# A change to a kernel

A Trainium2 kernel in raw Bass. Each change is traced through the code before it is run; then its result is given, and at the end why.

## The inputs

From the reference program:

~~~python
D_MODEL = 1024
BATCH = 1
SEQ = 1024
DEPTH = 1
CHUNK = 64
D_MIX = D_MODEL
ATT_HEADS = 8
ATT_KV_HEADS = 2
ATT_GROUP = ATT_HEADS // ATT_KV_HEADS
ATT_HEAD_DIM = 64
WINDOW = 128
WINDOW_CHUNKS = WINDOW // CHUNK
ML_HEADS = 4
ML_QK_DIM = 64
ML_V_DIM = 128
ML_CONV = 4
ML_F_BIAS_LO = 3.0
ML_F_BIAS_HI = 6.0
FFN_DIM = 2816
FFN_CONV = 3
EPS = 1e-6
ATT_Q_W = ATT_HEADS * ATT_HEAD_DIM
ATT_KV_W = ATT_KV_HEADS * ATT_HEAD_DIM
ML_QK_W = ML_HEADS * ML_QK_DIM
ML_V_W = ML_HEADS * ML_V_DIM
SPLIT_WIDTHS = (ATT_Q_W, ATT_KV_W, ATT_KV_W, ML_QK_W, ML_QK_W, ML_V_W, ML_V_W, ML_HEADS, ML_HEADS)
IN_W = ATT_Q_W + 2 * ATT_KV_W + 2 * ML_QK_W + 2 * ML_V_W + 2 * ML_HEADS
F_GATE_OFF = IN_W - ML_HEADS
kernel_name = 'hymba_swa_sink_mlstm_convffn'
_drawn_inputs = setup_inputs
def setup_inputs(seed: int = 0) -> dict:
    key = jax.random.key(seed)
    ks = jax.random.split(key, 16)
    f32 = jnp.float32
    def nrm(k, shape, scale):
        return jax.random.normal(k, shape, f32) * scale
    b_in = nrm(ks[3], (DEPTH, IN_W), 0.02)
    b_in = b_in.at[:, F_GATE_OFF:].add(jnp.linspace(ML_F_BIAS_LO, ML_F_BIAS_HI, ML_HEADS, dtype=f32))
    return {
        'x': nrm(ks[0], (BATCH, SEQ, D_MODEL), 1.0),
        'norm1_g': 1.0 + nrm(ks[1], (DEPTH, D_MODEL), 0.02),
        'w_in': nrm(ks[2], (DEPTH, D_MODEL, IN_W), D_MODEL ** -0.5),
        'b_in': b_in,
        'w_qk_conv': nrm(ks[4], (DEPTH, ML_CONV, 2 * ML_QK_W), ML_CONV ** -0.5),
        'b_qk_conv': nrm(ks[5], (DEPTH, 2 * ML_QK_W), 0.02),
        'attn_sinks': nrm(ks[6], (DEPTH, ATT_HEADS), 0.5),
        'g_att_out': 1.0 + nrm(ks[7], (DEPTH, ATT_Q_W), 0.02),
        'g_ml_out': 1.0 + nrm(ks[8], (DEPTH, ML_V_W), 0.02),
        'w_out': nrm(ks[9], (DEPTH, D_MIX, D_MODEL), D_MIX ** -0.5),
        'norm2_g': 1.0 + nrm(ks[10], (DEPTH, D_MODEL), 0.02),
        'w_up': nrm(ks[11], (DEPTH, D_MODEL, 2 * FFN_DIM), D_MODEL ** -0.5),
        'w_ffn_conv': nrm(ks[12], (DEPTH, FFN_CONV, 2 * FFN_DIM), FFN_CONV ** -0.5),
        'b_ffn_conv': nrm(ks[13], (DEPTH, 2 * FFN_DIM), 0.02),
        'w_down': nrm(ks[14], (DEPTH, FFN_DIM, D_MODEL), FFN_DIM ** -0.5),
        'final_g': 1.0 + nrm(ks[15], (D_MODEL,), 0.02),
    }
def setup_inputs(seed=0):
    import zlib
    import numpy as np
    out = dict(_drawn_inputs(seed))
    spreads = {}
    factors = {'b_qk_conv': 4.654,
     'attn_sinks': 8.0,
     'g_att_out': 5.317,
     'g_ml_out': 5.47,
     'norm2_g': 5.164,
     'b_ffn_conv': 5.125,
     'final_g': 2.866}
    for name, (base, spread) in spreads.items():
        noise = np.random.default_rng([zlib.crc32(name.encode()), seed]).standard_normal(out[name].shape)
        drawn = base * np.exp(spread * noise) if base else spread * noise
        out[name] = __import__('jax').numpy.asarray(drawn.astype(out[name].dtype))
    for name, factor in factors.items():
        out[name] = (out[name] * factor).astype(out[name].dtype)
    return out
~~~

## The kernel

This version passes the check below. Parts that the changes do not touch are left out, as marked.

~~~python
from contextlib import ExitStack
import concourse.bass as bass
from concourse import mybir
ALU = mybir.AluOpType
ACT = mybir.ActivationFunctionType
AX_X = mybir.AxisListType.X
F32 = mybir.dt.float32
F32R = mybir.dt.float32r
P = 128
D = 1024
S = 1024
NK = D // P
NT = S // P
# ... lines 14 to 65 left out
def hymba_kernel(nc, x, norm1_g, w_in, b_in, w_qk_conv, b_qk_conv, attn_sinks, g_att_out, g_ml_out,
# ... lines 67 to 75 left out
    with ExitStack() as ctx:
# ... lines 77 to 176 left out
        bank = [pz[0][:, 0:HALF], pz[0][:, HALF:], pz[1][:, 0:HALF], pz[1][:, HALF:]] + [p[:, :] for p in pd]
        names = """table_loaded vec_loaded gain_loaded gain_turned gain_ready small_loaded gate_w_loaded const_made mem_made vec_turned vec_ready
# ... lines 179 to 187 left out
            ml_gate_made ml_v_made ml_k_made ml_p_made ml_state_made ml_den ml_inv ml_divided ml_kept ml_squared ml_ones
# ... lines 189 to 193 left out
            x2_squared x2_mean x2_rooted x2_rstd y_scaled y_made y2_made y_stored""".split()
# ... lines 195 to 206 left out
            return bank[(4 + n) % 8]
        def final_scale(i, half):
            c = slice(half * HALF, (half + 1) * HALF)
            return nc.vector.scalar_tensor_tensor(
                out=y[i][:, c].rearrange("p (c t) -> p c t", c=4), in0=x1(i, half), scalar=rstd[:, i:i + 1],
                in1=final_gb[:, c].rearrange("p (c t) -> p c t", c=4), op0=ALU.mult, op1=ALU.mult)
        def keys(n):
            return (0, CHUNK) if n == 0 else ((n - 1) * CHUNK, 2 * CHUNK)
        def x1(i, half):
            if half == 0:
                return zq[:, 2 * i:2 * i + 2, :, :].rearrange("p n j d -> p (n j d)").rearrange("p (c t) -> p c t", c=4)
            return z[:, MV:MV + 4, i * P:(i + 1) * P]
        def h2(part, k):
            if k < 6:
                return (h2_hi_a, h2_lo_a)[part][:, k, :]
            return h2_b[:, 2 * part + k - 6, :]
        @block.sync
        def _(sp):
            def load_x(tiles):
                for i in tiles:
                    sp.dma_start(x_in[:, i, :], x_d[i * P:(i + 1) * P, :]).then_inc(x_loaded[i], 16)
            load_x(range(NT // 2))
            for b in range(1, ZT + 1):
                j = b - 1
                if b >= 2:
                    sp.wait_ge(s["z_split"], b - 1)
                dst = raw[:, b % 2, :].rearrange("p (k n) -> p k n", k=NK)
                if j < 4:
                    for kv in range(KV_HEADS):
                        c = (j + 4 * kv) * HD
                        sp.dma_start(dst[:, :, kv * HD:(kv + 1) * HD], w_in_d[:, :, c:c + HD])\
                          .then_inc(raw_loaded[b % 2], 16)
                else:
                    sp.dma_start(dst, w_in_d[:, :, j * P:(j + 1) * P]).then_inc(raw_loaded[b % 2], 16)
                if b == 1:
                    load_x(range(NT // 2, NT))
            for k in range(NK):
                if k < 2:
                    sp.wait_ge(s["z_split"], ZT + k)
                else:
                    sp.wait_ge(s["wo_split"], k - 1)
                if k < 4:
                    kv, a = k // 2, k % 2
                    for pp in range(2):
                        r = (kv * 4 + 2 * pp + a) * HD
                        sp.dma_start(raw[pp * HD:(pp + 1) * HD, (k + 1) % 2, :], w_out_d[r:r + HD, :])\
                          .then_inc(wo_loaded[(k + 1) % 2], 16)
                else:
                    r = 512 + (k - 4) * P
                    sp.dma_start(raw[:, (k + 1) % 2, :], w_out_d[r:r + P, :]).then_inc(wo_loaded[(k + 1) % 2], 16)
            for i in range(NT):
                if i < 2:
                    sp.wait_ge(s["ml_squared"], NT)
                else:
                    sp.wait_ge(s["x1_squared"], 2 * (i - 1))
                sp.dma_start(x_again[:, i % 2, :], x_d[i * P:(i + 1) * P, :]).then_inc(x_reloaded[i % 2], 16)
            def up_tile(c):
                return w_up_d[:, :, bass.ds(c * P, P)]
            def load_up(slot, c):
                sp.dma_start(raw[:, slot, :].rearrange("p (k n) -> p k n", k=NK), up_tile(c))\
                  .then_inc(ffn_loaded[slot], 16)
            def load_group(g, last):
                sp.wait_ge(s["ffn_split"], 6 * g + 1)
                load_up(0, 2 * g + 1)
                sp.wait_ge(s["ffn_split"], 6 * g + 2)
                load_up(1, FT + 2 * g + 1)
                for m in range(PAIRS):
                    sp.wait_ge(s["ffn_split"], 6 * g + 3 + m)
                    sp.dma_start(raw[:, m, :], w_down_d[:, bass.ds(2 * g + m, 1), :]).then_inc(ffn_loaded[m], 16)
                if not last:
                    sp.wait_ge(s["ffn_split"], 6 * g + 5)
                    load_up(0, 2 * g + 2)
                    sp.wait_ge(s["ffn_split"], 6 * g + 6)
                    load_up(1, FT + 2 * g + 2)
            sp.wait_ge(s["ml_summed"], NT)
            sp.dma_start(final_gb[:, :], final_g.partition_broadcast(P)).then_inc(s["final_g_loaded"], 16)
            sp.wait_ge(s["wo_split"], NK)
            load_up(0, 0)
            load_up(1, FT)
            with sp.Fori(0, GROUPS - 1) as g:
# ... lines 287 to 302 stand in the diff
            nc.gpsimd.memset(eps[:, :], EPS).then_inc(s["mem_made"], 1)
            nc.gpsimd.memset(one[:, :], 1.0).then_inc(s["mem_made"], 1)
            r = VEC_ROWS
            pool.dma_start(vec_rows[0:NK, 0, :], norm1_g[0, :].rearrange("(n p) -> n p", p=P))\
                .then_inc(s["gain_loaded"], 16)
            pool.dma_start(gate_w[:, :, :], w_in_d[:, :, GATES:GATES + 2 * ML_HEADS]).then_inc(s["gate_w_loaded"], 16)
            pool.wait_ge(s["mem_made"], 1)
            nc.gpsimd.affine_select(out=ident[:, :], in_=ident[:, :], compare_op=ALU.not_equal, fill=1.0,
                                    base=0, pattern=[[-1, P]], channel_multiplier=1).then_inc(s["const_made"], 1)
            nc.gpsimd.memset(raw[:, 0, :], 0.0).then_inc(s["gate_w_cleared"], 1)
            nc.gpsimd.memset(fold[:, :], 0.0).then_inc(s["mem_made"], 1)
            nc.gpsimd.memset(pair_rows[0:ML_HEADS, :, :], 1.0).then_inc(s["mem_made"], 1)
            nc.gpsimd.memset(reset[:, :], 1.0).then_inc(s["mem_made"], 1)
            nc.gpsimd.memset(m_prev[:, :], 0.0).then_inc(s["mem_made"], 1)
            for kv in range(KV_HEADS):
                pool.dma_start(vec_rows[r["b_in"]:r["b_in"] + 4, 0, kv * HD:(kv + 1) * HD],
                               b_in[0, kv * 4 * HD:(kv + 1) * 4 * HD].rearrange("(c d) -> c d", d=HD))\
                    .then_inc(s["vec_loaded"], 16)
            pool.dma_start(vec_rows[r["b_in"] + 4:r["b_in"] + ZT, 0, :], b_in[0, 4 * P:ZT * P].rearrange("(n p) -> n p", p=P))\
                .then_inc(s["vec_loaded"], 16)
            for name, src in (("g2", norm2_g), ("g_ml", g_ml_out), ("b_qk", b_qk_conv),
                              ("b_ffn", b_ffn_conv)):
                rows = src.shape[1] // P
                pool.dma_start(vec_rows[r[name]:r[name] + rows, 0, :], src[0, :].rearrange("(n p) -> n p", p=P))\
                    .then_inc(s["vec_loaded"], 16)
            ga = g_att_out[0, :].rearrange("(v u a d) -> v a u d", v=2, u=2, a=2)
            for kv in range(2):
                pool.dma_start(vec_rows[r["g_att"] + 2 * kv:r["g_att"] + 2 * kv + 2, 0, :]
                               .rearrange("a (u d) -> a u d", u=2), ga[kv]).then_inc(s["vec_loaded"], 16)
            pool.dma_start(vec_rows[r["w_qk"]:r["w_qk"] + 4 * ML_TAPS, 0, :],
                           w_qk_conv[0].rearrange("t (n p) -> (t n) p", p=P)).then_inc(s["vec_loaded"], 16)
            for t in range(FFN_TAPS):
                row = t % 2 * 2 * FT
                pool.dma_start(vec_rows[row:row + 2 * FT, 1 + t // 2, :],
                               w_ffn_conv[0, t, :].rearrange("(n p) -> n p", p=P)).then_inc(s["vec_loaded"], 16)
            for a, col in ((0, 0), (32, ML_HEADS)):
                pool.dma_start(gate_b[a:a + ML_HEADS, :], b_in[0, GATES + col:GATES + col + ML_HEADS]
                               .rearrange("(n a) -> n a", a=1)).then_inc(s["small_loaded"], 16)
            pool.dma_start(sinks[:, :], attn_sinks[0, :].partition_broadcast(P)).then_inc(s["small_loaded"], 16)
            pool.wait_ge(s["mem_made"], 7)
            nc.gpsimd.memset(reset[:, 0:S:P], 0.0).then_inc(s["const_made"], 1)
            for n, off in enumerate((0, 64, -64)):
                if n:
                    pool.wait_ge(s["const_made"], 2 + n)
                nc.gpsimd.affine_select(out=fold[:, :], in_=fold[:, :], compare_op=ALU.not_equal, fill=1.0,
                                        base=off, pattern=[[-1, P]], channel_multiplier=1)\
                    .then_inc(s["const_made"], 1)
            nc.gpsimd.affine_select(out=pair_rows[0:ML_HEADS, :, :].rearrange("h r (e d) -> h r e d", e=2),
                                    in_=pair_rows[0:ML_HEADS, :, :].rearrange("h r (e d) -> h r e d", e=2),
                                    compare_op=ALU.is_equal, fill=0.0, base=0,
                                    pattern=[[-2, 2], [-1, 2], [0, 64]], channel_multiplier=1)\
                .then_inc(s["const_made"], 1)
            pool.wait_ge(s["x_turned"], 16)
            nc.gpsimd.memset(row_a[0:36, :], 0.0).then_inc(s["const_made"], 1)
            nc.gpsimd.memset(row_c[0:ML_HEADS, :], 0.0).then_inc(s["const_made"], 1)
            pool.wait_ge(s["inter_made"], 1)
            pool.dma_start(inter_d, row_c[0:ML_HEADS, :]).then_inc(s["rows_stored"], 16)
            pool.wait_ge(s["row_step"], ROW_NEGMAX)
            pool.dma_start(negmax_d, row_d[0:ML_HEADS, :]).then_inc(s["rows_stored"], 16)
            pool.wait_ge(s["rows_stored"], 32)
            for h in range(ML_HEADS):
                pool.dma_start(decay[:, h, :], negmax_d[h, :].partition_broadcast(P))\
                  .then_inc(s["rows_spread"], 16)
                pool.dma_start(q_inter[(h % 2) * 64:(h % 2) * 64 + 64, h // 2, :],
                             inter_d[h, :].partition_broadcast(64)).then_inc(s["rows_spread"], 16)
            for i in range(NT):
                pool.wait_ge(s["decay_exp"], i + 1)
                d = decay[:, :, i * P:(i + 1) * P]
                nc.gpsimd.affine_select(out=d, in_=d, compare_op=ALU.is_ge, fill=0.0, base=0,
                                        pattern=[[0, ML_HEADS], [1, P]], channel_multiplier=-1)\
                    .then_inc(s["decay_made"], 1)
            for n in range(NC):
                _, kw = keys(n)
                pool.wait_ge(s["att_summed"], 3 * n + 3)
                p = probs[:, n % 2, :, 0:kw]
                nc.gpsimd.tensor_tensor(p, p, inv[:, n % 2, :].unsqueeze(2).to_broadcast([P, 4, kw]), ALU.mult)\
                    .then_inc(s["att_scaled"], 1)
            for i in range(NT):
                pool.wait_ge(s["ml_divided"], 2 * i + 2)
                pool.wait_ge(s["ml_gate_made"], i + 1)
# ... lines 383 to 385 left out
            for i in range(NT - 2):
                pool.wait_ge(s["y_scaled"], i + 1)
                nc.gpsimd.tensor_tensor(y[i][:, HALF:], y[i][:, HALF:], final_gb[:, HALF:], ALU.mult)\
                    .then_inc(s["y2_made"], 1)
# ... lines 390 to 674 left out
        def _(dve):
# ... lines 676 to 834 left out
            def ml_weigh(i):
# ... lines 836 to 843 left out
                last.then_inc(s["ml_p_made"], 1)
# ... lines 845 to 891 left out
                        nc.vector.scalar_tensor_tensor(out=new, in0=state[:, i % 2, r, :],
                                                       scalar=carry[:, r, i:i + 1], in1=add, op0=ALU.mult,
                                                       op1=ALU.add).then_inc(s["ml_state_made"], 1)
            def ml_out(i):
                u = i % 2
                dve.wait_ge(s["ml_summed"], i + 1)
                num = pz[0][:, :].rearrange("p (e c) -> p e c", e=2)[:, :, 0:2 * (ML_V + 1)]\
                    .rearrange("p e (r c) -> p e r c", r=2)
                d4 = den[:, u, :].rearrange("p (e r) -> p e r", e=2)
                nc.vector.scalar_tensor_tensor(out=d4, in0=num[:, :, :, ML_V], scalar=-1.0,
                                               in1=gates_t[:, 1, i, :].rearrange("p (r e) -> p e r", r=2),
                                               op0=ALU.mult, op1=ALU.max).then_inc(s["ml_den"], 1)
                dve.wait_ge(s["ml_den"], 2 * i + 1)
                nc.vector.tensor_tensor(d4, num[:, :, :, ML_V], d4, ALU.max).then_inc(s["ml_den"], 1)
                dve.wait_ge(s["ml_den"], 2 * i + 2)
                nc.vector.reciprocal(inv_den[:, u, :], den[:, u, :]).then_inc(s["ml_inv"], 1)
                dve.wait_ge(s["ml_inv"], i + 1)
                if i >= 2:
                    dve.wait_ge(s["ml_kept"], i - 1)
                for e in range(2):
                    nc.vector.tensor_tensor(ml_t[:, u, e:ML_HEADS:2, :], num[:, e, :, 0:ML_V],
                                            inv_den[:, u, 2 * e:2 * e + 2].unsqueeze(2).to_broadcast([P, 2, ML_V]),
                                            ALU.mult).then_inc(s["ml_divided"], 1)
            def mix_scale(i):
                if i == 0:
                    dve.wait_ge(s["att_rooted"], 1)
                    nc.vector.reciprocal(r_att[:, :], r_att0[:, :])
                dve.wait_ge(s["norm_rooted"], i + 1)
                nc.vector.reciprocal(r_ml[:, i, :], r_ml0[:, i, :]).then_inc(s["norm_made"], 1)
                dve.wait_ge(s["norm_made"], i + 1)
                for n in (2 * i, 2 * i + 1):
                    v = zq[:, n, :, :]
                    nc.vector.tensor_scalar(v, v, r_att[:, n:n + 1], None, ALU.mult)
                v = z[:, MV:MV + 4, i * P:(i + 1) * P]
                nc.vector.tensor_tensor(v, v, r_ml[:, i, :].unsqueeze(2).to_broadcast([P, ML_HEADS, P]), ALU.mult)\
                    .then_inc(s["mix_scaled"], 1)
            def mix_low(i):
                dve.wait_ge(s["mix_hi_made"], i + 1)
                nc.vector.tensor_tensor(mix_lo[i % 2][:, :, :].rearrange("p k t -> p (k t)"), pz[1][:, :],
                                        mix_hi[i % 2][:, :, :].rearrange("p k t -> p (k t)").bitcast(F32),
                                        ALU.subtract).then_inc(s["mix_lo_made"], 1)
            def add_x(i, half):
                if half == 0:
                    dve.wait_ge(x_reloaded[i % 2], 16 * (i // 2 + 1))
                dve.wait_ge(s["out_done"], 2 * i + half + 1)
                nc.vector.tensor_tensor(x1(i, half), x_again[:, i % 2, half * HALF:(half + 1) * HALF]
                                        .rearrange("p (c t) -> p c t", c=4),
                                        bank[4 + (2 * i + half) % 4].rearrange("p (c t) -> p c t", c=4), ALU.add)\
                    .then_inc(s["x1_added"], 1)
            def x1_scale(i):
                dve.wait_ge(s["x1_rooted"], i + 1)
                nc.vector.reciprocal(rstd[:, i:i + 1], root[:, i:i + 1]).then_inc(s["x1_rstd"], 1)
                dve.wait_ge(s["x1_rstd"], i + 1)
                if i:
                    dve.wait_ge(s["h2_turned"], i)
                for half in range(2):
                    last = nc.vector.tensor_scalar(x_hat2[:, half * HALF:(half + 1) * HALF]
                                                   .rearrange("p (c t) -> p c t", c=4), x1(i, half),
                                                   rstd[:, i:i + 1], None, ALU.mult)
                last.then_inc(s["x1_scaled"], 1)
            def h2_low(i):
                dve.wait_ge(s["h2_turned"], i + 1)
                if i:
                    dve.wait_ge(s["h2_lo_made"], i)
                for half in range(2):
                    k = slice(half * 4, half * 4 + 4)
                    last = nc.vector.tensor_tensor(h2_f[:, k, :], h2_bank(i, half).rearrange("p (k t) -> p k t", k=4),
                                                   column("g2", half * 4, 4).unsqueeze(2).to_broadcast([P, 4, P]),
                                                   ALU.mult)
                last.then_inc(s["h2_f_made"], 1)
                dve.wait_ge(s["h2_hi_made"], i + 1)
                t = slice(i * P, (i + 1) * P)
                nc.vector.tensor_tensor(h2_lo_a[:, :, t], h2_f[:, 0:6, :], h2_hi_a[:, :, t].bitcast(F32), ALU.subtract)
                nc.vector.tensor_tensor(h2_b[:, 2:4, t], h2_f[:, 6:8, :], h2_b[:, 0:2, t].bitcast(F32), ALU.subtract)\
                    .then_inc(s["h2_lo_made"], 1)
            def up_low(m):
                dve.wait_ge(s["ffn_hi_made"], m + 1)
                nc.vector.tensor_tensor(w_lo[m][:, :], raw[:, m, :], w_hi[m][:, :].bitcast(F32), ALU.subtract)\
                    .then_inc(s["ffn_split"], 1)
            ml_carry(0)
# ... lines 972 to 986 stand in the diff
                if i + 2 < NT:
                    mix_scale(i + 2)
                add_x(i, 0)
                if i == NT - 1:
                    up_low(0)
                if i >= 1:
                    h2_low(i - 1)
                add_x(i, 1)
                x1_scale(i)
            up_low(1)
            h2_low(NT - 1)
            def group(g, first, last):
                def low(m, dst, hi):
                    dve.wait_ge(s["ffn_hi_made"], 6 * g + m + 1)
                    nc.vector.tensor_tensor(dst, raw[:, m % 2, :], hi.bitcast(F32), ALU.subtract)\
                        .then_inc(s["ffn_split"], 1)
                def taps(m):
                    pair, up = m // 2, m % 2
                    dve.wait_ge(s["conv_first"], 4 * g + m + 1)
                    c = 2 * g + pair + FT * up
                    dst = (conv_g, conv_u)[up][:, pair, :]
                    nc.vector.scalar_tensor_tensor(out=dst[:, 1:], in0=pz[up][:, 0:S - 1],
                                                   scalar=vec[:, bass.ds(c + (VEC_A + 2 * FT), 1)], in1=dst[:, 1:],
                                                   op0=ALU.mult, op1=ALU.add).then_inc(s["conv_tap"], 1)
                    dve.wait_ge(s["conv_tap"], 4 * g + m + 1)
                    nc.vector.scalar_tensor_tensor(out=dst[:, 2:], in0=pz[up][:, 0:S - 2],
                                                   scalar=vec[:, bass.ds(c + VEC_A, 1)], in1=dst[:, 2:],
                                                   op0=ALU.mult, op1=ALU.add).then_inc(s["conv_made"], 1)
                def product(pair):
                    dve.wait_ge(s["silu_made"], 2 * g + pair + 1)
                    dve.wait_ge(s["conv_made"], 4 * g + 2 * pair + 2)
                    nc.vector.tensor_tensor(conv_g[:, pair, :], conv_g[:, pair, :], conv_u[:, pair, :], ALU.mult)\
                        .then_inc(s["prod_made"], 1)
                def act_low(pair):
                    dve.wait_ge(s["act_hi_made"], 2 * g + pair + 1)
                    nc.vector.tensor_tensor(act_lo[:, pair, :], conv_g[:, pair, :], act_hi[:, pair, :].bitcast(F32),
                                            ALU.subtract).then_inc(s["act_split"], 1)
                low(2, w_lo[0][:, :], w_hi[0][:, :])
                taps(0)
                low(3, w_lo[1][:, :], w_hi[1][:, :])
                if not first:
                    adds(g - 1, 0, 1)
                taps(1)
                if not first:
                    adds(g - 1, 1, 6)
                product(0)
                if not first:
                    adds(g - 1, 6, 16)
                act_low(0)
                for m in range(PAIRS):
                    low(4 + m, wd_lo[:, m, :], wd_hi[:, m, :])
                if not last:
                    low(6, w_lo[0][:, :], w_hi[0][:, :])
                taps(2)
                if not last:
                    low(7, w_lo[1][:, :], w_hi[1][:, :])
                taps(3)
                product(1)
                act_low(1)
            def add(g, n):
                dve.wait_ge(s["down_done"], 16 * g + n + 1)
                v = x1(n // 2, n % 2)
                src = last_bank(n) if isinstance(g, int) and g == GROUPS - 1 else bank[4 + n % 4]
                nc.vector.tensor_tensor(v, v, src.rearrange("p (c t) -> p c t", c=4), ALU.add)\
                    .then_inc(s["down_added"], 1)
            def adds(g, a, b):
                for n in range(a, b):
                    add(g, n)
            group(0, True, False)
            with dve.Fori(1, GROUPS - 1) as g:
                group(g, False, False)
            group(GROUPS - 1, False, True)
            dve.wait_ge(s["final_g_loaded"], 16)
            def finish(i):
                dve.wait_ge(s["x2_rooted"], i + 1)
                nc.vector.reciprocal(rstd[:, i:i + 1], root[:, i:i + 1]).then_inc(s["x2_rstd"], 1)
                dve.wait_ge(s["x2_rstd"], i + 1)
                final_scale(i, 0).then_inc(s["y_made"], 1)
                if i >= NT - 2:
                    final_scale(i, 1).then_inc(s["y_made"], 1)
# ... lines 1067 to 1072 left out
        def _(pe):
# ... lines 1074 to 1188 left out
                    ins = mm(bank[7][:, j * HD:(j + 1) * HD], probs_t[0:kw, n % 2, j, :],
                             v[0:kw, kv * HD:(kv + 1) * HD], start=True, stop=True)
                ins.then_inc(s["att_done"], 1)
            def attention(block):
                def beside(half):
                    n = att_step(block, half)
                    if n == -1:
                        turn_values()
                    if 0 <= n < NC:
                        score(n)
                    if 0 <= n - 3 < NC:
                        attend(n - 3)
                    if 0 <= n - 2 < NC:
                        turn_probs(n - 2)
                    if n == 20:
                        ml_score(0)
                return beside
            def ml_score(i):
                t = slice(i * P, (i + 1) * P)
                if i == 0:
                    pe.wait_ge(s["qk_made"], 4)
                    pe.wait_ge(s["z_evac"], ZT)
                else:
                    pe.wait_ge(s["ml_p_made"], i)
                for h in range(ML_HEADS):
                    rows = slice((h % 2) * 64, (h % 2) * 64 + 64)
                    ins = mm(bank[2 + h % 2][:, (h // 2) * P:(h // 2 + 1) * P], z[rows, MK + h // 2, t],
                             z[rows, MQ + h // 2, t], start=True, stop=True)
                ins.then_inc(s["ml_scored"], 1)
                if i:
                    pe.wait_ge(s["ml_k_made"], i)
                for r in range(2):
                    ins = nc.tensor.transpose(bank[4][:, r * P:(r + 1) * P], z[:, MK + r, t], ident[:, :])
                ins.then_inc(s["ml_k_turned"], 1)
                if i:
                    pe.wait_ge(s["ml_v_made"], i)
                for h in range(ML_HEADS):
                    ins = nc.tensor.transpose(bank[5][:, h * P:(h + 1) * P], z[:, MV + h, t], ident[:, :])
                ins.then_inc(s["ml_v_turned"], 1)
            def ml_turn_gate(i):
                if i:
                    pe.wait_ge(s["ml_gate_made"], i)
                else:
                    pe.wait_ge(s["z_evac"], ZT + 1)
                for h in range(ML_HEADS):
                    ins = nc.tensor.transpose(bank[6][:, h * P:(h + 1) * P], z[:, MO + h, i * P:(i + 1) * P],
                                              ident[:, :])
                ins.then_inc(s["ml_o_turned"], 1)
            def ml_state(i):
                pe.wait_ge(s["ml_k_made"], i + 1)
                pe.wait_ge(s["ml_v_made"], i + 1)
                if i:
                    pe.wait_ge(s["ml_state_made"], 2 * i)
                else:
                    pe.wait_ge(s["att_kept"], NC)
                for h in range(ML_HEADS):
                    rows = slice((h % 2) * 64, (h % 2) * 64 + 64)
                    ins = mm(bank[7][rows, (h // 2) * 256:(h // 2) * 256 + ML_V + 1],
                             ml_k[:, i % 2, h * ML_QK:(h + 1) * ML_QK], ml_v[:, i % 2, h, :], start=True, stop=True)
                if i == 0:
                    pe.wait_ge(s["att_squared"], NC)
                    ins = mm(bank[7][:, HALF - NC:], fold[:, :], sq_att[:, :], start=True, stop=True)
                ins.then_inc(s["ml_stated"], 1)
            def ml_sum(i):
                pe.wait_ge(s["ml_p_made"], i + 1)
                pe.wait_ge(s["ml_v_made"], i + 1)
                if i:
                    pe.wait_ge(s["ml_divided"], 2 * i)
                    pe.wait_ge(s["ml_state_made"], 2 * i)
                    pe.wait_ge(s["q_inter_made"], 2)
                for h in range(ML_HEADS):
                    rows = slice((h % 2) * 64, (h % 2) * 64 + 64)
                    c = (h % 2) * HALF + (h // 2) * (ML_V + 1)
                    dst = pz[0][:, c:c + ML_V + 1]
                    ins = mm(dst, ml_p[:, i % 2, h % 2, h // 2, :], ml_v[:, i % 2, h, :], start=True, stop=i == 0)
                    if i:
                        ins = mm(dst, q_inter[rows, h // 2, i * P:(i + 1) * P], state[rows, i % 2, h // 2, :],
                                 start=False, stop=True)
                ins.then_inc(s["ml_summed"], 1)
            def turn_mix(i):
                pe.wait_ge(s["mix_scaled"], i + 1)
                if i:
                    pe.wait_ge(s["mix_lo_made"], i)
                for n in (2 * i, 2 * i + 1):
                    for kv in range(2):
                        dst = pz[1][:, 2 * kv * P:(2 * kv + 2) * P].rearrange("p (a t) -> p a t", a=2)
                        c = (n % 2) * CHUNK
                        nc.tensor.transpose(dst[:, :, c:c + CHUNK],
                                            zq[:, n, 2 * kv:2 * kv + 2, :].rearrange("p j d -> p (j d)"), ident[:, :])
                for h in range(ML_HEADS):
                    ins = nc.tensor.transpose(pz[1][:, (4 + h) * P:(5 + h) * P], z[:, MV + h, i * P:(i + 1) * P],
                                              ident[:, :])
                ins.then_inc(s["mix_turned"], 1)
            def out_project(i, beside):
                u = i % 2
                pe.wait_ge(s["mix_lo_made"], i + 1)
                for half in range(2):
                    n = 2 * i + half
                    if n >= 4:
                        pe.wait_ge(s["x1_added"], n - 3)
                    c = slice(half * HALF, (half + 1) * HALF)
                    for k in range(NK):
                        if half and k == NK // 2:
                            beside()
                        if n == 0:
                            pe.wait_ge(s["wo_split"], k + 1)
                        mm(bank[4 + n % 4], mix_hi[u][:, k, :], wo_hi[:, k, c], start=k == 0, stop=False)
                        mm(bank[4 + n % 4], mix_hi[u][:, k, :], wo_lo[:, k, c], start=False, stop=False)
                        ins = mm(bank[4 + n % 4], mix_lo[u][:, k, :], wo_hi[:, k, c], start=False, stop=k == NK - 1)
                    ins.then_inc(s["out_done"], 1)
            def turn_h2(i):
                pe.wait_ge(s["x1_scaled"], i + 1)
                if i:
                    pe.wait_ge(s["h2_f_made"], i)
                for k in range(NK):
                    ins = nc.tensor.transpose(h2_bank(i, k // 4)[:, k % 4 * P:(k % 4 + 1) * P],
                                              x_hat2[:, k * P:(k + 1) * P], ident[:, :])
                ins.then_inc(s["h2_turned"], 1)
            for b in range(ATT_BLOCK, ZT + 1):
                z_block(b, attention(b))
            ml_state(0)
            for i in range(NT):
                if i + 1 < NT:
                    ml_score(i + 1)
                ml_turn_gate(i)
                if i == NT - 1:
                    turn_mix(0)
                ml_sum(i)
                if i + 2 < NT:
                    ml_state(i + 1)
            for i in range(NT):
                if i + 1 < NT:
                    turn_mix(i + 1)
                def beside():
                    if i:
                        turn_h2(i - 1)
                out_project(i, beside)
            def up(g, m):
                q = (0, 1, 2, 3)[m]
                pe.wait_ge(s["ffn_split"], 6 * g + q + 1)
                pe.wait_ge(s["conv_made"], 4 * g + m - 1)
                u = m % 2
                project(pz[u], w_hi[u], w_lo[u], h2).then_inc(s["up_done"], 1)
            def down_parts(dst, k, n, first, last):
                i, c = n // 2, slice((n % 2) * HALF, (n % 2 + 1) * HALF)
                ah, al = (v[:, k, i * P:(i + 1) * P] for v in (act_hi, act_lo))
                mm(dst, ah, wd_hi[:, k, c], start=first, stop=False)
                mm(dst, ah, wd_lo[:, k, c], start=False, stop=False)
                return mm(dst, al, wd_hi[:, k, c], start=False, stop=last)
            def down(g):
                pe.wait_ge(s["act_split"], 2 * g + 2)
                pe.wait_ge(s["ffn_split"], 6 * g + 6)
                for n in range(2 * NT):
                    if isinstance(g, int) and g == 0:
                        if n >= 4:
                            pe.wait_ge(s["down_added"], n - 3)
                    else:
                        pe.wait_ge(s["down_added"], 16 * g + n - 3)
                    for k in range(PAIRS):
                        ins = down_parts(bank[4 + n % 4], k, n, k == 0, k == PAIRS - 1)
                    ins.then_inc(s["down_done"], 1)
            def down_last(g):
                pe.wait_ge(s["act_split"], 2 * g + 1)
                pe.wait_ge(s["ffn_split"], 6 * g + 5)
                for n in range(8):
                    if n < 4:
# ... lines 1355 to 1407 left out
~~~

## The check

Each version is built for the chip and then run in the instruction-level simulator with its race detector on. The run must end, and the outputs must be finite and agree with the reference within bounds. A version can fail by a data race, a semaphore race, a deadlock, NaN or inf, wrong values, a read of memory that it has not written, or a refusal by the build. The simulator fills memory that was never written with NaN and refuses most reads of bytes that still belong to an earlier tile. The race detector takes semaphore waits and drains, with what follows from them, as order. Queue order serves between TensorE's matmuls and transposes, except in the row-tile case below; on another engine it does not order a compute instruction's write after an earlier compute instruction's read, whatever the distance. It also counts as data races, when nothing orders them, two engines on one PSUM bank and 32-partition quadrant, reads included; two matmuls from different row tiles of one tiling mode into one bank and quadrant; and two Pool instructions in which different Q7 cores both read or both write the same 16 partitions, the cores being counted from each operand's start partition. A wait on an engine's compute instruction covers its earlier compute instructions. Most reads of SBUF or PSUM bytes last written under another tensor's name are refused, padding included.

## Change 1, to the kernel above

~~~diff
--- before.py
+++ after.py
@@ -287,16 +287,19 @@
                 load_group(g, False)
             load_group(GROUPS - 1, True)
             for i in range(NT):
-                if i < NT - 2:
-                    sp.wait_ge(s["y_made"], i + 1)
-                    sp.wait_ge(s["y2_made"], i + 1)
+                if i < NT - 1:
+                    if i < NT - 2:
+                        sp.wait_ge(s["y_made"], i + 1)
+                        sp.wait_ge(s["y2_made"], i + 1)
+                    else:
+                        sp.wait_ge(s["y_made"], i + 2)
                     sp.dma_start(out_d[i * P:(i + 1) * P, :], y[i][:, :]).then_inc(s["y_stored"], 16)
                 else:
                     for half in range(2):
                         c = slice(half * HALF, (half + 1) * HALF)
-                        sp.wait_ge(s["y_made"], NT - 2 + 2 * (i - NT + 2) + half + 1)
+                        sp.wait_ge(s["y_made"], NT + half + 1)
                         sp.dma_start(out_d[i * P:(i + 1) * P, c], y[i][:, c]).then_inc(s["y_stored"], 16)
-            sp.wait_ge(s["y_stored"], 16 * (NT + 2))
+            sp.wait_ge(s["y_stored"], 16 * (NT + 1))
         @block.gpsimd
         def _(pool):
             nc.gpsimd.memset(ident[:, :], 0.0).then_inc(s["mem_made"], 1)
@@ -972,15 +975,14 @@
             for i in range(NT):
                 if i + 1 < NT:
                     ml_weigh(i + 1)
-                if i == NT - 2:
-                    mix_scale(0)
-                    mix_scale(1)
                 if i == NT - 1:
                     mix_low(0)
                 ml_out(i)
                 wo_low(i)
                 if i + 2 < NT:
                     ml_carry(i + 1)
+                if i in (NT - 4, NT - 3):
+                    mix_scale(i - NT + 4)
             for i in range(NT):
                 if i + 1 < NT:
                     mix_low(i + 1)
~~~

### Trace

1. The diff by hunk.
 - Sync queue, output stores: tile `NT-2` (6) becomes one whole-row store instead of two halves. The waits on `y_made` are renumbered, and the final wait drops from `16 * (NT + 2)` to `16 * (NT + 1)`.
 - Vector queue, ML loop: `mix_scale(0)` and `mix_scale(1)` leave the head of trip `NT-2` (6). They go to the ends of trips 4 and 5, and touch `r_att`, `r_ml`, `zq`, the `MV` part of `z`, `norm_made` and `mix_scaled`.

2. Does the store of each tile wait for all writers of `y[i]`? In `finish(i)`, `final_scale(i, 0)` raises `y_made` once for each tile, and `if i >= NT - 2:` adds a second increment for `final_scale(i, 1)`. The running count is therefore 1 to 6 for tiles 0 to 5, 7 and 8 for tile 6, and 9 and 10 for tile 7. For i = 0 the waits are `y_made` 1 and `y2_made` 1. For i = 5 they are 6 and 6, and Pool's `for i in range(NT - 2)` gives exactly six `y2_made`. These trips are unchanged.

3. For i = 6 the new branch is `sp.wait_ge(s["y_made"], i + 2)`, which is 8. That is the second half of tile 6, and it comes after the first half's increment on the same vector queue. A wait on an engine's compute instruction covers its earlier compute instructions, so both halves of `y[6]` have landed. Pool writes only tiles 0 to 5, so leaving out `y2_made` loses no order.

4. For i = 7, `NT + half + 1` gives 9 and then 10. The old formula, `NT - 2 + 2 * (i - NT + 2) + half + 1`, gave 6 + 2 + half + 1, also 9 and 10. Nothing moves there.

5. Is the final count reachable? Seven whole stores and two halves make nine DMAs of 16, or 144. The wait is `16 * (NT + 1)` = 144. The Trainium skill's DMA page says only the full increment shows that all data has landed. The last wait asks for the sum of all nine stores, so no partial fill can meet it. The store hunk closes.

6. Now the moved calls. `range(NT)` with `if i in (NT - 4, NT - 3)` gives trip 4: `mix_scale(0)`, and trip 5: `mix_scale(1)`. The later loop still calls `mix_scale(i + 2)` for 2 to 7. Each index runs once, in order, so the increments of `norm_made` and `mix_scaled` keep their counts 1 to 8. `norm_made >= i + 1` is still met by the call's own reciprocal.

7. Is `r_att` ready before its use? In call 0, `nc.vector.reciprocal(r_att[:, :], r_att0[:, :])` carries no increment. It precedes the `r_ml` reciprocal, whose `norm_made` is waited for before `tensor_scalar(v, v, r_att[:, n:n + 1], ...)`. The vector page warns of a stale per-partition scalar without a semaphore; that wait covers both reciprocals.

8. Could the early in-place writes meet a reader or writer? Call 0 writes `zq[:, 0:2]` and `z[:, MV:MV+4, 0:128]`; call 1 writes `zq[:, 2:4]` and columns 128 to 255. The tensor engine's reads of those `MV` columns are the value transposes in `ml_score(0)` and `ml_score(1)`. They raise `ml_v_turned`. The chain goes through `ml_v_made`, which `ml_sum` waits for, and `ml_out(0)` and `ml_out(1)` wait on `ml_summed`. By trip 4 the vector engine has waited for `ml_summed` 5, so both transposes are past.

9. Later transposes, such as `ml_score(6)` and `ml_score(7)`, read columns 768 and above. They share no bytes with tiles 0 and 1. `turn_mix(0)` reads after `mix_scaled >= 1`, and `turn_mix(1)` after 2. Earlier increments can only release these sooner, and `turn_mix(0)` still sits in tensor trip 7.

10. Could `turn_mix` be released too early for `pz[1]`? It is placed by the tensor queue after `ml_turn_gate(7)`, and its place does not change. Its next writer, `turn_mix(1)`, waits on `mix_lo_made >= 1`. The mover touches no PSUM.

11. What of the removed order at trip 6? In the old code `ml_out(6)` followed the scales. It reads `pz[0]`, `gates_t`, `den` and `inv_den`, and writes `ml_t`. None of these is named by `mix_scale`, so `ml_out(6)` needs nothing from the scales. `ml_carry(5)` and `ml_carry(6)` now run before calls 0 and 1; the printed part writes `state`, also apart from them.

12. The harder question is a cycle. `mix_scale(0)` waits for `att_rooted >= 1` and `norm_rooted >= 1` at the end of trip 4. At that point the vector queue has issued `ml_weigh(0..5)`, `ml_out(0..4)` and `ml_carry` up to 5. It holds back `ml_weigh(6)` and `ml_out(5)`. Formerly the same waits stood after `ml_weigh(7)` and `ml_out(5)`.

13. Data needs first. The source of `att_rooted` is the product `fold` by `sq_att` in `ml_state(0)`, waiting on `att_squared` NC; that is before the ML loop. The source of `norm_rooted` 1 is tile 0 of the ML output. `ml_divided >= 2` comes from `ml_out(0)`, and Pool's keeping for tile 0 also needs `ml_gate_made >= 1`, whose transposes are in tensor trip 0. `ml_out(4)` itself waits for `ml_kept >= 3`, so tiles 0 to 2 have been kept by then. Call 1 follows `ml_out(5)`, which waits for `ml_kept >= 4`. By data alone, both roots are ready.

14. Queue order is the remaining risk. The scalar engine's program, which presumably issues the roots, is left out. If it placed the first root behind a step for tile 6 or 7 that needs `ml_score(7)`, a cycle would form: `ml_score(7)` waits `ml_p_made` 7, from `ml_weigh(6)`, which now stands behind `mix_scale(0)`. Likewise `ml_sum(6)` needs `ml_divided` 12, from `ml_out(5)`. If the roots for tiles 0 and 1 are issued soon after their squares, nothing waits in a ring. The printed lines show no such step for tiles 6 or 7 ahead of the root, and the deciding lines are not printed.

15. Does anything on the tensor or Pool queue hold up tile 0's chain? In tensor trip 5, `ml_score(6)` and `ml_sum(5)` need `ml_p_made` 6 (`ml_weigh(5)`, done), and `ml_sum(5)` needs `ml_divided` 10 (`ml_out(4)`, done). Pool's keeping loop at tile 4 needs `ml_divided` 10, done. Both queues are ahead of the need.

16. Operands, memory and engines of the moved instructions are the same, so build legality does not change.

17. Weighing: the store hunk is exact, and the moved scales have semaphores for all their printed sources. The riskiest new access is the early in-place write of `z[:, MV:MV + 4, 0:P]`, closed by `dve.wait_ge(s["norm_rooted"], i + 1)`. The one open danger is a deadlock from the unseen scalar order, ranked as possible but not shown. The forecast is a pass.

Verdict before the run: it passes the check (chance of passing: 63 in 100).

### Result

The version failed with a data race.

~~~text
PsumBankConflict: PSUM bank conflict (core 0): PE WRITE(pz1) and the earlier DVE READ(pz1) both use PSUM bank 2, partitions 0-31, and nothing orders them: the earlier instruction is DVE instruction #336 and engine PE is only synchronized with DVE instructions through #328.
Prior Instruction I-2027 : DVE TensorScalarPtr wait:S[ml_summed]>=6 out=[dt.float32@ml_p_82_set+512:[[1024, 128], [1, 256]]] in=[dt.float32@pz1_set:[[1024, 128], [1, 256]], 0.125, dt.float32@decay_92_set+896:[[4096, 128], [2048, 2], [1, 128]]] op0=AluOpType.mult reverse0=False op1=AluOpType.mult reverse1=False apply_transpose=False is_tensor_scalar_addr=False is_scalar_tensor_tensor=True is_tensor_tensor_scan=False negate_second_output=False 
Current Instruction I-4161 :  PE Matmult wait:S[mix_scaled]>=1 out=[dt.float32@pz1_set:[[1024, 128], [128, 2], [1, 64]]] in=[dt.float32@ident_set:[[128, 128], [1, 128]], dt.float32@zq_60_set:[[4096, 128], [1, 128]]] start_tensor_calc=True stop_tensor_calc=True is_transpose=True tile_size=(128, 128) tile_position=(0, 0) 
~~~

## Trying a fix

The tensor engine's transpose in `turn_mix(0)`, waiting for `mix_scaled` 1, writes `pz1` while vector instruction #336 may still read it. That reader is `ml_weigh(7)`: its `decay` offset 896 is 7 * 128. It reads the scores that `ml_score(7)` put in banks 2 and 3, the halves of `pz[1]`. Formerly `mix_scale(0)` followed `ml_weigh(7)` in trip 6, so `mix_scaled` 1 covered the read. The line `if i in (NT - 4, NT - 3):` puts it in trip 4; the tensor engine knows the vector queue only through #328. Step 10 looked at the next writer, not this reader. A repair needs a wait for `ml_p_made` `NT` ahead of the first transpose. `turn_mix` itself is the place, since the early scales stay; later calls follow `mix_lo_made`.

~~~diff
--- before.py
+++ after.py
@@ -1272,4 +1272,6 @@
                 if i:
                     pe.wait_ge(s["mix_lo_made"], i)
+                else:
+                    pe.wait_ge(s["ml_p_made"], NT)
                 for n in (2 * i, 2 * i + 1):
                     for kv in range(2):
~~~

`ml_p_made` rises once per `ml_weigh`, so `NT` means that the reads of `pz[1]` in `ml_weigh(7)` and all earlier vector work are done. That restores the order the old position gave for these reads. No ring forms through the new wait: `ml_score(7)` and `ml_sum(6)` stand earlier in the tensor queue, and `ml_sum(7)` right after `turn_mix(0)` asks for the same count. The remaining risk is an unprinted access that also leaned on the late scales; it weighs little. Chance of passing: 90 in 100.

The patched version passed the check.

The run confirms that the new wait in `turn_mix(0)` closes the conflict on `pz1` and that no second fault shows in the simulator; the patched version was not run on a chip. The patch cures the fault and keeps both moved scales and the store hunk. "A repair needs a wait for `ml_p_made`" is too strong: a wait for `ml_divided` 14, which `ml_out(6)` raises after `ml_weigh(7)` on the vector queue, would give the same order (not run).

## Why change 1 failed

A wait on an engine's compute instruction covers its earlier compute instructions, so the late scale's increment used to vouch for a read that it never named. The rule that decides is the check's, and the PSUM page of the Trainium skill agrees: two engines on one bank and quadrant collide. The hazard is real on a chip: where the two accesses meet, the collision is a hardware error, and the transposes can overwrite the last tile's scores before they are read (not run).

The trace in hindsight. Step 10 asked the right question about `pz[1]` but closed it on "its place does not change" and "The mover touches no PSUM". Step 9 had just noted that the earlier increments "can only release these sooner".

The printed code pointed to the reader, though most of the body of `ml_weigh` is left out: `ml_score` writes `bank[2 + h % 2]` and, before the next tile, waits on `ml_p_made`, which `ml_weigh` raises. Counting the waits on the tensor queue gives `ml_p_made` 7, in `ml_score(7)` and `ml_sum(6)`, before `turn_mix(0)`, with 8 needed.

Step 11 examined the lost order at trip 6 for `ml_out(6)` and skipped `ml_weigh(7)`, which stood before the removed calls. It also says `ml_carry(5)` and `ml_carry(6)` "now" run before the calls; in the old code both ran before both calls, and after the change `ml_carry(6)` follows call 0.

Step 17 called the in-place write of `z` the riskiest access and a deadlock the one open danger; both judgments miss the write of `pz[1]` that the early increment releases. The deadlock that step 14 left open does not occur in the patched version, which keeps the moved calls. The store recount in steps 2 to 5 holds.

To carry over. When an instruction that raises a semaphore is moved earlier on its queue, list the instructions it used to follow and now precedes, and check whether any waiter on that semaphore relied on it, with no other wait, to order its own later accesses after theirs to the same bytes or to the same PSUM bank and quadrant.
